# A change to a kernel

A Trainium2 kernel in raw Bass. Each change is traced through the code before it is run; then its result is given, and at the end why.

## The inputs

From the reference program:

~~~python
D_MODEL = 1024
BATCH = 1
SEQ = 512
DEPTH = 2
DEC_BATCH = 8
DEC_SEQ = 1
PAST_LEN = 2048
PAGE_SIZE = 128
N_A_LAYERS = DEPTH // 2
N_B_LAYERS = DEPTH - N_A_LAYERS
D_FF = 2816
HG_HEADS = 8
HG_DK = D_MODEL // HG_HEADS
HG_DV = D_MODEL // HG_HEADS
HG_CHUNK = 64
MLA_HEADS = 8
QK_NOPE = 128
QK_ROPE = 64
V_HEAD = 128
KV_RANK = 256
Q_RANK = 384
ROPE_THETA = 10000.0
Q_BLOCK = 128
EPS = 1e-6
SM_SCALE = (QK_NOPE + QK_ROPE) ** -0.5
kernel_name = 'hgrn2_mla_yoco_macaron_step'
_drawn_inputs = setup_inputs
def setup_inputs(seed: int = 0) -> dict:
    key = jax.random.key(seed)
    ks = iter(jax.random.split(key, 40))
    D = D_MODEL
    n_pages = PAST_LEN // PAGE_SIZE
    n_pool = (DEC_BATCH * n_pages * 5) // 4
    def nrm(shape, scale):
        return scale * jax.random.normal(next(ks), shape, jnp.float32)
    def gain(shape):
        return 1.0 + nrm(shape, 0.02)
    page_table = jax.random.permutation(next(ks), n_pool)[: DEC_BATCH * n_pages]
    page_table = page_table.reshape(DEC_BATCH, n_pages).astype(jnp.int32)
    return {
        'x_prompt': nrm((BATCH, SEQ, D), 1.0),
        'x_sample': nrm((DEC_BATCH, DEC_SEQ, D), 1.0),
        'c_prompt': nrm((BATCH, D), 1.0),
        'c_sample': nrm((DEC_BATCH, D), 1.0),
        'state_hgrn': nrm((N_A_LAYERS, DEC_BATCH, HG_HEADS, HG_DK, HG_DV), 0.5),
        'cache_ckv': nrm((n_pool, PAGE_SIZE, KV_RANK), 1.0),
        'cache_krope': nrm((n_pool, PAGE_SIZE, QK_ROPE), 1.0),
        'page_table': page_table,
        'w_ada': nrm((DEPTH, D, 9 * D), 0.5 * D ** -0.5),
        'b_ada': nrm((DEPTH, 9 * D), 0.02),
        'g_norm': gain((DEPTH, 3, D)),
        'w_ffn_gu': nrm((DEPTH, 2, D, 2 * D_FF), D ** -0.5),
        'w_ffn_down': nrm((DEPTH, 2, D_FF, D), D_FF ** -0.5),
        'hg_w_in': nrm((N_A_LAYERS, D, 4 * D), D ** -0.5),
        'hg_lb': nrm((N_A_LAYERS + 1, D), 0.5),
        'hg_g_out': gain((N_A_LAYERS, D)),
        'hg_w_out': nrm((N_A_LAYERS, D, D), D ** -0.5),
        'kv_w_ada': nrm((D, 2 * D), 0.5 * D ** -0.5),
        'kv_b_ada': nrm((2 * D,), 0.02),
        'kv_g_norm': gain((D,)),
        'kv_w_down': nrm((D, KV_RANK + QK_ROPE), D ** -0.5),
        'kv_g_latent': gain((KV_RANK,)),
        'kv_w_uk': nrm((KV_RANK, MLA_HEADS, QK_NOPE), KV_RANK ** -0.5),
        'kv_w_uv': nrm((KV_RANK, MLA_HEADS, V_HEAD), KV_RANK ** -0.5),
        'q_w_down': nrm((N_B_LAYERS, D, Q_RANK), D ** -0.5),
        'q_g_norm': gain((N_B_LAYERS, Q_RANK)),
        'q_w_up': nrm((N_B_LAYERS, Q_RANK, MLA_HEADS, QK_NOPE + QK_ROPE), Q_RANK ** -0.5),
        'attn_w_out': nrm((N_B_LAYERS, MLA_HEADS * V_HEAD, D), (MLA_HEADS * V_HEAD) ** -0.5),
        'g_final': gain((D,)),
    }
def setup_inputs(seed=0):
    import zlib
    import numpy as np
    out = dict(_drawn_inputs(seed))
    spreads = {}
    factors = {'cache_ckv': 5.157,
     'cache_krope': 8.0,
     'g_norm': 3.114,
     'hg_g_out': 8.0,
     'kv_g_norm': 8.438,
     'kv_g_latent': 8.012,
     'q_g_norm': 8.0,
     'g_final': 2.732,
     'kv_b_ada': 2.759}
    for name, (base, spread) in spreads.items():
        noise = np.random.default_rng([zlib.crc32(name.encode()), seed]).standard_normal(out[name].shape)
        drawn = base * np.exp(spread * noise) if base else spread * noise
        out[name] = __import__('jax').numpy.asarray(drawn.astype(out[name].dtype))
    for name, factor in factors.items():
        out[name] = (out[name] * factor).astype(out[name].dtype)
    return out
~~~

## The kernel

This version passes the check below. Parts that the changes do not touch are left out, as marked.

~~~python
from contextlib import ExitStack, contextmanager
import concourse.bass as bass
from concourse import mybir
F32 = mybir.dt.float32
F32R = mybir.dt.float32r
U32 = mybir.dt.uint32
I32 = mybir.dt.int32
ALU = mybir.AluOpType
ACT = mybir.ActivationFunctionType
AX_X = mybir.AxisListType.X
P = 128
D = 1024
KD = D // P
NP = 512
NS = 8
NT = NP + NS
HT = NT // 2
NX = NT + 2
HIDDEN = (slice(0, HT), slice(HT, NT))
# ... lines 20 to 24 left out
H = 8
# ... lines 26 to 36 left out
RAW = 4
AHEAD = 2
SLOT = 2048
LAND = 64
ADA_K = 2
ADA_S = KD // ADA_K
# ... lines 43 to 45 left out
C_L0, C_KV, C_L1 = 0, 72, 88
NMOD = 160
V_NORM, V_FINAL, V_KVN, V_LAT, V_Q, V_HG, V_LB = 0, 48, 56, 64, 66, 69, 77
NVEC = 93
# ... lines 50 to 53 left out
ADA_FIRST = 2
LATE = 26
ADA_ROUNDS = {(0, 0): (3, 2), (0, 1): (3, 2), (1, 0): (3, 0), (1, 1): (0, 0)}
def _stream():
    def ffn(l, j):
        out = []
# ... lines 60 to 67 stand in the diff
class Tally:
    def __init__(self):
        self.n, self.per, self.i = {}, {}, None
    def add(self, key, by=1):
        self.n[key] = self.n.get(key, 0) + by
    def at(self, key, extra=0, times=1):
        v = self.n.get(key, 0) * times + extra
        if self.i is not None and self.per.get(key, 0):
            return self.i * (self.per[key] * times) + v
        return v
# ... lines 78 to 82 left out
    def loop(self, eng, count, per):
        before = dict(self.n)
# ... lines 85 to 88 left out
        for k in list(self.n):
            step = self.n[k] - before.get(k, 0)
# ... lines 91 to 115 stand in the diff
def build(nc, a, y_prompt, y_sample, st_prompt, st_sample, ckv_prompt, kr_prompt, ckv_sample, kr_sample):
    ctx = ExitStack()
    with ctx:
        at = [(nc.sbuf_base + 63) // 64 * 64]
# ... lines 120 to 136 left out
        def sem(name):
            return ctx.enter_context(nc.semaphore(name))
        x = place("x", [P, KD, NT])
        hn = at[0]
        hn_hi = place("hn_hi", [P, KD, NX], F32R)
        hn_lo = place("hn_lo", [P, KD, NX], F32R)
# ... lines 143 to 146 left out
        bias = place("bias", [P, NMOD])
        vec = place("vec", [P, NVEC])
# ... lines 149 to 156 left out
        ones = place("ones", [P, P])
        eps = place("eps", [P, 1])
# ... lines 159 to 168 left out
        idx = place("idx", [P, NS], I32)
# ... lines 170 to 183 left out
        sq = place("sq", [P, 2, NT])
        root = place("root", [P, NT])
        rstd = place("rstd", [P, NT])
        tn = place("tn", [P, 2, NT])
        ar = at[0] = scr + 16704
        end = nc.sbuf_usable_end
# ... lines 190 to 201 left out
        (og, gg, qs, fg, kk, vv), e3 = group(
            ar, ("og", [P, H, NT], F32), ("gg", [P, H, NT], F32), ("qs", [P, 2, NT], F32), ("fg", [P, 2, NT], F32),
            ("kk", [P, 2, NT], F32), ("vv", [P, 2, NT], F32))
        (sgs, s1), e19 = group(scr, ("sgs", [P, 2, NT], F32), ("s1", [P, NT], F32))
        sgx, s2 = sgs[:, 0, :], sgs[:, 1, :]
        (attn, vn, kn_n, tot), e4 = group(
# ... lines 208 to 214 stand in the diff
            after_hnb, ("z", [P, QK, NT], F32), ("zr", [P, NT], F32), ("nat", [P, 2, KV + ROPE], F32))
# ... lines 216 to 247 left out
        pair = [ps[:, 2 * b:2 * b + 2, 0:HT] for b in range(3)]
        def two(ap):
            return ap.rearrange("p (h n) -> p h n", h=2)
# ... lines 251 to 257 left out
        slot_used = sem("slot_multiplied")
# ... lines 259 to 268 left out
        chain = sem("vector_step")
# ... lines 270 to 273 left out
        sq_done = sem("squares_made")
        stats_done = sem("squares_summed")
        root_done = sem("root_taken")
        x_root_s = sem("sample_root_taken")
        amod_done = sem("modulation_ready")
# ... lines 279 to 285 stand in the diff
        up_read = sem("up_chunk_read")
        hid_done = sem("hidden_chunk_split")
        res_done = sem("residual_chunk_multiplied")
        x_upd = sem("x_chunk_updated")
# ... lines 290 to 294 left out
        i_read = sem("i_chunk_read")
        q_ready = sem("recurrent_query_ready")
        v_ready = sem("recurrent_value_ready")
        g_ready = sem("recurrent_gate_ready")
        g_read = sem("g_chunk_read")
        fk_done = sem("forget_and_key_made")
        att_done = [sem(f"att_bank_multiplied{j}") for j in range(2)]
        att_read = [sem(f"att_bank_read{j}") for j in range(2)]
# ... lines 303 to 361 left out
        ada_v = [a["w_ada"][l].rearrange("(k p) n -> p k n", p=P) for l in range(2)]
        kvada_v = a["kv_w_ada"].rearrange("(k p) n -> p k n", p=P)
# ... lines 364 to 367 left out
        hgo_v = a["hg_w_out"][0].rearrange("(k p) n -> p k n", p=P)
# ... lines 369 to 379 left out
        def _(sp):
# ... lines 381 to 389 left out
            def columns(view, col, width, k0=0, kn=KD):
                h = (kn + 1) // 2
                def loads(w):
                    d = w[:, 0:kn * width].rearrange("p (k n) -> p k n", k=kn)
                    return [(d[:, 0:h, :], view[:, k0:k0 + h, bass.ds(col, width)]),
                            (d[:, h:kn, :], view[:, k0 + h:k0 + kn, bass.ds(col, width)])]
                return slot(loads)
# ... lines 397 to 401 left out
            def ada(view, col, s):
                columns(view, col, D, ADA_K * s, ADA_K)
# ... lines 404 to 424 left out
            def hgrn_project(h, g0):
                def loads(w):
                    d = w.rearrange("p (k g n) -> p k g n", k=KD, g=2)
                    return [(d[:, :, g, :], hg_v[:, :, g0 + g, bass.ds(h * P, P)]) for g in range(2)]
                slot(loads)
# ... lines 430 to 432 left out
            ffn(0, 0, ada_v[0], ADA_FIRST * D)
            for g in range(2):
# ... lines 435 to 452 stand in the diff
                             kvd_v[:, :, KV:KV + ROPE]) for s in range(2)])
            ffn(1, 0, ada_v[1], 6 * D)
# ... lines 455 to 563 left out
        def _(pe):
            T = Tally()
            def split():
                T.add("lo")
                pe.wait_ge(split_done, T.at("lo"))
            def slabs(kn, width):
                b = T.n.get("slot", 0) % RAW
                return (w_hi[:, b, 0:kn * width].rearrange("p (k n) -> p k n", k=kn),
                        w_lo[b][:, 0:kn * width].rearrange("p (k n) -> p k n", k=kn))
# ... lines 573 to 579 left out
            def tile(m, halves, wh, wl, xh, xl, start, stop):
                for t in range(2):
                    mm = passes(m, t, halves[t], wh, wl, xh, xl, start, stop)
                return mm
            def chunk(m, halves, hi, lo, col, xh, xl, kn):
                for k in range(kn):
                    mm = tile(m, halves, hi[:, k, col:col + P], lo[:, k, col:col + P], xh[:, k, :], xl[:, k, :],
                              k == 0, k == kn - 1)
                return mm
# ... lines 589 to 607 left out
            def ada_comb():
                pe.wait_ge(rows_copied, T.at("ada"))
                if T.n.get("comb", 0) or T.i is not None:
                    pe.wait_ge(mods_added, T.at("comb"))
                for j in range(2):
                    mm = pe.transpose(ps[:, 7, j * P:(j + 1) * P], rows[:, j * P:(j + 1) * P], ident)
                mm.then_inc(comb_done, 1)
                T.add("comb")
# ... lines 616 to 632 left out
            def fresh_pair(hi, lo, xh, xl, stats, released=None):
# ... lines 634 to 654 left out
                ends = []
                for m in range(2):
                    c = slice(m * P, (m + 1) * P)
                    for k in range(KD):
# ... lines 659 to 672 stand in the diff
                pe.wait_ge(gate_read, T.at("up", 1))
                if first:
                    pe.wait_ge(x_upd, T.at("res", 1))
# ... lines 676 to 715 left out
            def ffn(l, j, xh, xl, hid, stats=True):
                due = False
                for half, mn in ((0, MFA), (1, MFB)):
# ... lines 719 to 737 left out
                    T.add("hid", mn)
# ... lines 739 to 760 stand in the diff
                    pe.wait_ge(att_read[b], T.at(f"att{b}", 1))
                    T.add("att")
                    T.add(f"att{b}")
                    return ps[:, 4 + b, :], att_done[b]
                for kind, j, n in events:
# ... lines 766 to 772 left out
                    elif kind == "tiles":
                        for idx in range(j, j + n):
                            c, k = divmod(idx, KD)
                            hi, lo = slabs(KD, 2 * P)
                            if k == 0:
# ... lines 778 to 787 left out
                                else:
                                    pe.wait_ge(f_read, T.at("proj", 1))
                            col = (c % 2) * P
                            mm = tile(c % 2, NORMED, hi[:, k, col:col + P], lo[:, k, col:col + P], hn_hi[:, k, :],
                                      hn_lo[:, k, :], k == 0, k == 7)
                            if k == 7:
                                mm.then_inc(slot_used if c % 2 else proj_mid, 1)
                                if c % 2:
# ... lines 796 to 807 stand in the diff
                        pe.wait_ge(fk_done, T.at("head", 1))
                        pe.wait_ge(q_ready, T.at("head", 1))
                        for c in range(4):
                            mm = pe.transpose(out[:, c * P:(c + 1) * P], vv[:, q, c * P:(c + 1) * P], ident)
                        mm.then_inc(done, 1)
# ... lines 813 to 840 left out
                    elif kind == "out":
# ... lines 842 to 849 left out
                        mm.then_inc(done, 1)
                    elif kind == "outs":
                        out, done = att()
                        pe.wait_ge(ss_done, T.at("head", 3, 2))
# ... lines 854 to 880 stand in the diff
            pe.transpose(ps[:, 5, 0:NVEC], vrow[:], ident[0:NVEC, 0:NVEC])
            pe.transpose(ps[:, 5, 128:128 + C_L1], brow0[:], ident[0:C_L1, 0:C_L1])
# ... lines 883 to 895 left out
            for _ in range(ADA_FIRST):
                for s in range(ADA_S):
                    ada(s)
# ... lines 899 to 912 stand in the diff
            pe.wait_ge(x_upd, T.at("res", 1))
            z_end, slot_end = fresh_pair(hi, lo, hn_hi, hn_lo, True, (x_upd, T.at("res", 2)))
            z_end.then_inc(z_done, 1)
            slot_end.then_inc(slot_used, 1)
# ... lines 917 to 1143 left out
                    mm = pe.matmul(o, wl, ol_hi[:, r, :, h], start=False, stop=(r == 1))
# ... lines 1145 to 1151 stand in the diff
                s, n = (slice(t * P, (t + 1) * P), P) if t < 4 else (slice(NP, NT), NS)
# ... lines 1153 to 1171 left out
        def _(act):
# ... lines 1173 to 1186 left out
            def ada(slab):
                split_hi()
                if slab == ADA_S - 1:
                    act.wait_ge(slot_used, T.at("slot", 1))
                    if T.n.get("ada", 0) or T.i is not None:
                        act.wait_ge(comb_done, T.at("ada"))
                    act.activation(rows[:], ps[:, 6, 0:ADA_W], ACT.Copy).then_inc(rows_copied, 1)
                    T.add("ada")
                T.add("slot")
# ... lines 1196 to 1206 left out
            def x_square(c, wait=None):
                if wait is not None:
                    act.wait_ge(*wait)
                if c >= 2:
                    act.wait_ge(xsq_added, T.at("xn", c - 1, KD - 1))
                act.activation(sq[:, c % 2, :], x[:, c, :], ACT.Square).then_inc(xsq_done, 1)
            def updated(c):
                return x_upd, T.at("res", 3 + c)
# ... lines 1215 to 1220 left out
            def scaled(c, xh):
                if c == 0:
                    act.wait_ge(amod_done, T.at("norm", 1))
                    T.add("norm")
                act.activation(xh[:, c, 0:NP], x[:, c, 0:NP], ACT.Copy, scale=amod[:, c, 0:1]).then_inc(aff_done, 1)
# ... lines 1226 to 1255 left out
            def out_projection(xh):
                for c in range(0, KD, 2):
                    split_hi()
                    T.add("slot")
                    for n in (c, c + 1):
# ... lines 1261 to 1266 stand in the diff
                    T.add("att")
                    T.add(f"att{b}")
                    return ps[:, 4 + b, :], att_done[b], T.at(f"att{b}"), att_read[b]
                for kind, j, n in events:
                    if kind in ("tiles", "fresh"):
                        if j in (0, LATE) or n == 16:
                            split_hi()
                        for c in range(4):
# ... lines 1275 to 1290 left out
                            else:
                                act.wait_ge(g_read, T.at("proj", 1))
                                act.wait_ge(q_ready, T.at("proj", 1))
                                hn = 0 if h is None else h + 1
                                act.activation(sgx.unsqueeze(1), gg[:, bass.ds(hn, 1), :], ACT.Sigmoid, bias=bcol[:, 4:5]
# ... lines 1296 to 1305 stand in the diff
                        act.activation(vn[:].rearrange("p c k -> p (c k)"), src, ACT.Copy).then_inc(read, 1)
                    elif kind == "kt":
                        src, done, count, read = att()
                        act.wait_ge(done, count)
                        act.activation(kn_n[:].rearrange("p c k -> p (c k)"), src, ACT.Copy).then_inc(read, 1)
                    elif kind == "outer":
                        src, done, count, read = att()
# ... lines 1313 to 1317 left out
                        mm.then_inc(read, 1)
                    elif kind == "out":
                        src, done, count, read = att()
                        act.wait_ge(done, count)
                        act.activation(og[:, bass.ds(h, 1), 0:NP], src.unsqueeze(1), ACT.Copy).then_inc(read, 1)
# ... lines 1323 to 1355 stand in the diff
            for _ in range(AHEAD):
                split_hi()
# ... lines 1358 to 1361 left out
            act.activation(vec[:], ps[:, 5, 0:NVEC], ACT.Copy).then_inc(start_c, 1)
# ... lines 1363 to 1371 left out
            for c in range(KD):
                x_square(c, (x_placed, KD + 1))
# ... lines 1374 to 1386 stand in the diff
                act.activation(dst, dst, ACT.Identity, bias=bcol[:, n % 3:n % 3 + 1]).then_inc(z_ready, 1)
            split_hi()
# ... lines 1389 to 1416 left out
            def att():
                b = T.n.get("att", 0) % 2
                T.add("att")
                T.add(f"att{b}")
                return ps[:, 4 + b, :], att_done[b], T.at(f"att{b}"), att_read[b]
# ... lines 1422 to 1509 left out
        def _(dve):
            T = Tally()
            def link(ins):
                ins.then_inc(chain, 1)
                T.add("chain")
                dve.wait_ge(chain, T.at("chain"))
# ... lines 1516 to 1540 left out
            def ada_slot():
                split_lo()
                T.add("slot")
            def split_act(src, hi, lo, done=None):
                link(dve.tensor_copy(hi, src))
                ins = dve.tensor_tensor(lo, src, hi, ALU.subtract)
                if done is not None:
                    ins.then_inc(done, 1)
# ... lines 1549 to 1556 left out
            def make_gate(base, factor):
                dve.wait_ge(mods_added, T.at("comb"))
                if T.n.get("res", 0):
                    dve.wait_ge(x_upd, T.at("res", 2, 2))
                link(dve.tensor_scalar(gate[:], mods[:, base:base + KD, :].rearrange("p c s -> p (c s)"), factor, None,
                                       ALU.mult))
# ... lines 1563 to 1572 left out
            def scaled(c, xh, xl):
                dve.wait_ge(aff_done, T.at("hn", c + 1))
                dve.scalar_tensor_tensor(xl[:, c, 0:NP], x[:, c, 0:NP], amod[:, c, 0:1], xh[:, c, 0:NP], ALU.mult,
                                         ALU.subtract).then_inc(hn_done, 1)
# ... lines 1577 to 1582 left out
            def norm(xh, xl):
                T.add("xn")
                dve.wait_ge(x_root_s, T.at("xn"))
                link(dve.reciprocal(rs8[:], root8[:]))
                samples(xh, xl)
                dve.wait_ge(x_root, T.at("xn"))
                dve.reciprocal(rstd[:, 0:NP], root[:, 0:NP])
                link(dve.memset(rstd[:, NP:NT], 1.0))
            def column(n, m):
                return dve.tensor_copy(bcol[:, n:n + 1], ps[:, 2 * m + 1, HT:HT + 1])
            def hidden(m, hid, col=None, fresh=None):
# ... lines 1594 to 1607 left out
                dve.tensor_tensor(two(hf[:]), pair[1], two(rstd[:]), ALU.mult).then_inc(up_read, 1)
                dve.wait_ge(up_read, T.at("up", 2))
                dve.wait_ge(silu_done, T.at("up", 1))
                link(dve.scalar_tensor_tensor(hf[:], hf[:], bcol[:, 2 + b:3 + b], sg[:, b, :], ALU.add, ALU.mult))
# ... lines 1612 to 1619 stand in the diff
                xc = x[:, bass.ds(c, 1), :]
                g0 = gate[:, bass.ds(c * SEQS, 1)]
                link(dve.tensor_tensor(t9[:, m, 0:NS], pair[m][:, 1, HT - NS:HT], gate[:, bass.ds(c * SEQS + 1, NS)],
# ... lines 1623 to 1628 left out
            def prepared(c, xh, xl):
                add_square(c)
                if xh is not None:
                    scaled(c, xh, xl)
# ... lines 1633 to 1647 left out
            def ffn(l, j, gate_base, hid, fresh=None, following=None, col=0):
                due = None
                for half, mn in ((0, MFA), (1, MFB)):
# ... lines 1651 to 1665 left out
                    else:
                        modulation(*following)
# ... lines 1668 to 1673 stand in the diff
                xh, xl = following[2:]
# ... lines 1675 to 1684 left out
            def hgrn_step(events, q, h, hnext, ada_col=None):
                def att():
                    b = T.n.get("att", 0) % 2
                    T.add("att")
                    T.add(f"att{b}")
                    return ps[:, 4 + b, :], att_done[b], T.at(f"att{b}"), att_read[b]
                for kind, j, n in events:
                    if kind in ("tiles", "fresh"):
# ... lines 1693 to 1721 left out
                    elif kind == "finish":
# ... lines 1723 to 1726 left out
                        elif j == 1:
# ... lines 1728 to 1730 left out
                            dve.tensor_scalar(kk[:, 1 - q, :], s2, ub, None, ALU.mult).then_inc(fk_done, 1)
                        else:
                            dve.wait_ge(act_part, T.at("proj", 2, 2))
                            g = gg[:, bass.ds(hnext, 1), :]
# ... lines 1735 to 1744 stand in the diff
                        src, done, count, read = att()
                        dve.wait_ge(done, count)
# ... lines 1747 to 1779 left out
                    elif kind == "outer":
# ... lines 1781 to 1783 left out
                        if j == 0:
                            dve.wait_ge(ss_in[q], T.at(f"head{q}", 16, 16))
                        for b in range(4):
                            t = 4 * j + b
                            ins = dve.scalar_tensor_tensor(ss[:, q, t, :], ss[:, q, t, :], fg[:, q, NP + t:NP + t + 1],
                                                           kvo[:, b, :], ALU.mult, ALU.add)
# ... lines 1790 to 1813 stand in the diff
                link(dve.reciprocal(tn[:, 1, :], root[:]))
# ... lines 1815 to 1818 left out
            dve.sem_inc(up_read, 1)
# ... lines 1820 to 1849 left out
            for c in range(KD):
                if c < KD - 1:
                    add_square(c)
# ... lines 1853 to 1866 stand in the diff
                    dve.wait_ge(z_done, 1 + 2 * (n // 3))
                else:
                    dve.wait_ge(slot_used, T.at("slot", 1))
# ... lines 1870 to 1908 left out
            def att():
                b = T.n.get("att", 0) % 2
                T.add("att")
                T.add(f"att{b}")
                return ps[:, 4 + b, :], att_done[b], T.at(f"att{b}"), att_read[b]
# ... lines 1914 to 2057 left out
_OUTS = [(1, NP, D), (NS, 1, D), (1, 1, H, P, P), (1, NS, H, P, P), (1, NP, KV), (1, NP, ROPE), (NS, 1, KV),
# ... lines 2059 to 2095 left out
    outs = [nc.dram_tensor(f"out_{i}", s, _mybir.dt.float32, kind="ExternalOutput").ap() for i, s in enumerate(_OUTS)]
# ... lines 2097 to 2099 left out
~~~

## The check

Each version is built for the chip and then run in the instruction-level simulator with its race detector on. The run must end, and the outputs must be finite and agree with the reference within bounds. A version can fail by a data race, a semaphore race, a deadlock, NaN or inf, wrong values, a read of memory that it has not written, or a refusal by the build. The simulator fills memory that was never written with NaN and refuses most reads of bytes that still belong to an earlier tile. The race detector takes semaphore waits and drains, with what follows from them, as order. Queue order serves between TensorE's matmuls and transposes, except in the row-tile case below; on another engine it does not order a compute instruction's write after an earlier compute instruction's read, whatever the distance. It also counts as data races, when nothing orders them, two engines on one PSUM bank and 32-partition quadrant, reads included; two matmuls from different row tiles of one tiling mode into one bank and quadrant; and two Pool instructions in which different Q7 cores both read or both write the same 16 partitions, the cores being counted from each operand's start partition. A wait on an engine's compute instruction covers its earlier compute instructions. Most reads of SBUF or PSUM bytes last written under another tensor's name are refused, padding included.

## Change 1, to the kernel above

~~~diff
--- before.py
+++ after.py
@@ -60,8 +60,8 @@
         for mn, rounds in zip((MFA, MFB), ADA_ROUNDS[l, j]):
             out += [SLOT, 0] * (ADA_S * rounds) + [SLOT] * (mn - ADA_S * rounds) + [mn // 2 * 256] * 8
         return out
-    hgrn = [SLOT, 0, 0, SLOT, 0, 0] + [SLOT, 0, SLOT, 0] * 7 + [0] * 2
-    return ([0] * (ADA_S * ADA_FIRST) + ffn(0, 0) + hgrn + [SLOT] * 4 + ffn(0, 1) + [SLOT, KD * P] + ffn(1, 0)
+    hgrn = [SLOT, 0, 0, SLOT, 0, 0] + [SLOT, 0, SLOT, 0] * 8
+    return ([0] * (ADA_S * ADA_FIRST) + ffn(0, 0) + hgrn + [SLOT] * 2 + ffn(0, 1) + [SLOT, KD * P] + ffn(1, 0)
             + [SLOT, KD * P] + [QK * 384, RK * 256, RK * 256] * 4 + [RK * D] + [SLOT] * 4 + ffn(1, 1))
 STREAM = _stream()
 SLOTS = len(STREAM)
@@ -91,25 +91,26 @@
             assert step == per.get(k, 0), (k, step, per.get(k, 0))
             self.n[k] = before.get(k, 0) + count * step
         self.per = {}
-def hgrn_events(project, slab=None):
-    t = (lambda a, n: [("tiles", a, n)]) if project else (lambda a, n: [])
-    ada = (lambda j: [("ada", slab + j, 0)]) if slab is not None else (lambda j: [])
-    comb = (lambda j: [("comb", j, 0)]) if slab == ADA_S - 2 else (lambda j: [])
+def hgrn_events(slab, normed=True):
+    t = lambda a, n: [("tiles", a, n)]
     g = lambda kind, j=0: [(kind, j, 0)]
-    fin = (lambda c: [("finish", c, 0)]) if project else (lambda c: [])
-    return (g("vt") + t(0, 3) + g("level", 0) + t(3, 3) + g("level", 1) + t(6, 3) + g("level", 2) + fin(0) + t(9, 3)
-            + g("level", 3) + t(12, 2) + g("outer", 0) + t(14, 2) + ada(0) + g("level", 4) + fin(1) + t(16, 2)
-            + g("level", 5) + t(18, 2) + g("outer", 1) + t(20, 2) + g("level", 6) + t(22, 2) + g("level", 7)
-            + t(24, 2) + g("kt") + t(26, 2) + g("state") + t(28, 2) + g("out") + t(30, 2) + ada(1)
-            + g("outs") + comb(0) + fin(3))
+    ada = lambda j: g("ada", slab + j)
+    norm = lambda kind: g(kind) if normed else []
+    comb = g("comb") if slab == ADA_S - 2 else []
+    return (g("vt") + t(0, 3) + g("level", 0) + t(3, 3) + g("level", 1) + t(6, 3) + g("level", 2) + g("finish", 0)
+            + t(9, 3) + g("level", 3) + t(12, 2) + g("outer", 0) + t(14, 2) + ada(0) + g("level", 4) + g("finish", 1)
+            + norm("square") + t(16, 2) + g("level", 5) + t(18, 2) + g("outer", 1) + t(20, 2) + g("level", 6) + t(22, 2)
+            + norm("stat") + g("level", 7) + t(24, 2) + g("outs", normed) + g("kt") + t(26, 2) + g("state") + norm("invert")
+            + t(28, 2) + g("out") + t(30, 2) + ada(1) + comb + g("finish", 3) + norm("apply") + g("end"))
 def last_events():
-    events, out, h = hgrn_events(False), [], 0
-    for e in events:
-        out.append(e)
-        if e[0] in ("level", "outer") and h < H - 1:
-            out.append(("norm", h, 0))
-            h += 1
-    return out + [("norm", n, 0) for n in range(h, H + 1)]
+    t = lambda a, n: [("first_out", a, n)]
+    g = lambda kind, j=0: [(kind, j, 0)]
+    return (g("vt") + t(0, 2) + g("level", 0) + t(2, 2) + g("level", 1) + t(4, 2) + g("level", 2) + t(6, 2)
+            + g("level", 3) + t(8, 2) + g("outer", 0) + t(10, 2) + g("level", 4) + g("square", 1) + t(12, 2) + g("level", 5)
+            + t(14, 2) + g("ada", 2) + g("outer", 1) + t(16, 2) + g("level", 6) + t(18, 2) + g("stat") + g("level", 7)
+            + g("outs", True) + t(20, 2) + g("kt") + t(22, 2) + g("state") + g("invert") + g("out") + g("apply")
+            + t(24, 2) + g("end") + g("square", 2) + t(26, 2) + g("stat") + g("stats") + g("invert") + g("apply", 2) + t(28, 4)
+            + g("ada", 3) + g("comb"))
 def project_events():
     return [("fresh", 0, 16), ("finish", 0, 0), ("ada", 0, 0), ("ada", 1, 0), ("finish", 1, 0), ("tiles", 16, 16),
             ("ada", 2, 0), ("ada", 3, 0), ("comb", 0, 0), ("finish", 3, 0)]
@@ -208,7 +209,6 @@
             scr + 8448, ("attn", [P, NP], F32), ("vn", [P, 4, P], F32), ("kn_n", [P, 4, P], F32),
             ("tot", [P, NP], F32))
         (o_hi, o_lo), _ = group(ar, ("o_hi", [P, H, NT], F32R), ("o_lo", [P, H, NT], F32R))
-        norm_root, norm_t = [kk[:, 0, :], vv[:, 0, :]], [qs[:, 0, :], fg[:, 0, :]]
         (ss,), e5 = group(lat, ("ss", [P, 2, NS, P], F32))
         (kvo, st), e6 = group(e5, ("kvo", [P, 4, P], F32), ("st", [P, 4, P], F32))
         (z, zr, nat), e7 = group(
@@ -279,7 +279,11 @@
         aff_done = sem("modulated_chunk")
         hn_done = sem("hn_chunk_split")
         hs_done = sem("hn_samples_split")
+        head_sq = sem("head_squared")
+        head_root = sem("head_root_taken")
+        head_root_s = sem("head_sample_root_taken")
         head_hi = sem("head_normed")
+        o_part = sem("out_chunk_multiplied")
         silu_done = sem("gate_silu_taken")
         gate_done = sem("gate_chunk_multiplied")
         gate_read = sem("gate_chunk_read")
@@ -435,18 +439,17 @@
                 hgrn_project(0, 2 * g)
                 ada(ada_v[0], 7 * D, 2 * g)
                 ada(ada_v[0], 7 * D, 2 * g + 1)
-            for n, (view, col) in enumerate(((ada_v[0], 8 * D), (kvada_v, 0), (kvada_v, D))):
-                for q in range(2):
-                    for g in range(2):
-                        hgrn_project(2 * n + q + 1, 2 * g)
-                        ada(view, col, 2 * q + g)
+            turns = [(ada_v[0], 8 * D), (kvada_v, 0), (kvada_v, D), (ada_v[1], 0)]
+            for h in range(1, H):
+                for g in range(2):
+                    hgrn_project(h, 2 * g)
+                    view, col = turns[(h - 1) // 2]
+                    ada(view, col, 2 * ((h - 1) % 2) + g)
             for g in range(2):
-                hgrn_project(7, 2 * g)
-                ada(ada_v[1], 0, g)
-            for s in range(2, ADA_S):
-                ada(ada_v[1], 0, s)
-            for m in range(4):
-                columns(hgo_v, m * 256, 256)
+                columns(hgo_v, g * 512, 512, 0, 4)
+                ada(ada_v[1], 0, 2 + g)
+            for g in range(2):
+                columns(hgo_v, g * 512, 512, 4, 4)
             ffn(0, 1, ada_v[1], D)
             columns(kvd_v, 0, 256)
             slot(lambda w: [(w[:, 0:KD * P].rearrange("p (k n) -> p k n", k=KD)[:, :, s * ROPE:(s + 1) * ROPE],
@@ -659,14 +662,6 @@
                         mm = passes(m, 1, NORMED[1], hi[:, k, c], lo[:, k, c], xh[:, k, :], xl[:, k, :], k == 0, k == KD - 1)
                     ends.append(mm)
                 return ends
-            def out_pair(hi, lo, xh, xl):
-                for k in range(KD):
-                    pe.wait_ge(head_hi, k + 1)
-                    ends = []
-                    for m in range(2):
-                        c = slice(m * P, (m + 1) * P)
-                        ends.append(tile(m, HIDDEN, hi[:, k, c], lo[:, k, c], xh[:, k, :], xl[:, k, :], k == 0, k == KD - 1))
-                return ends
             def hidden(xh, xl, fresh=False, combine=False, first=False, stats=True):
                 hi, lo = slabs(KD, 2 * P)
                 split()
@@ -739,22 +734,39 @@
                     down(mn // 2, hid)
                 if due:
                     ada_comb()
-            def out_projection(xh, xl, fresh):
+            def out_projection(xh, xl):
                 for s in range(4):
                     hi, lo = slabs(KD, 256)
                     split()
-                    if fresh and s == 0:
-                        pe.wait_ge(x_upd, T.at("res", 2))
-                        ends = out_pair(hi, lo, xh, xl)
                     for m in range(2):
-                        if fresh and s == 0:
-                            mm = ends[m]
-                        else:
-                            pe.wait_ge(x_upd, T.at("res", m + 1))
-                            mm = chunk(m, HIDDEN, hi, lo, m * P, xh, xl, KD)
-                        mm.then_inc(slot_used if m else res_done, 1)
+                        pe.wait_ge(x_upd, T.at("res", m + 1))
+                        chunk(m, HIDDEN, hi, lo, m * P, xh, xl, KD).then_inc(slot_used if m else res_done, 1)
                     T.add("slot")
                     T.add("res", 2)
+            def out_tile(c, k, k0):
+                hi, lo = slabs(4, 512)
+                if k == k0:
+                    if c % 4 == 0:
+                        split()
+                    pe.wait_ge(x_upd, T.at("res", c + 1))
+                col = (c % 4) * P
+                mm = tile(c % 2, HIDDEN, hi[:, k - k0, col:col + P], lo[:, k - k0, col:col + P], o_hi[:, k, :], o_lo[:, k, :],
+                          k == k0, k == k0 + 3)
+                if k == k0 + 3:
+                    mm.then_inc(slot_used if c % 4 == 3 else o_part, 1)
+                    if c % 4 == 3:
+                        T.add("slot")
+            def second_out():
+                for c in range(2):
+                    for k in range(4, 7):
+                        out_tile(c, k, 4)
+                pe.wait_ge(head_hi, H)
+                for c in range(2):
+                    out_tile(c, 7, 4)
+                for c in range(2, KD):
+                    for k in range(4, KD):
+                        out_tile(c, k, 4)
+                T.add("res", KD)
             def hgrn_step(events, q, first):
                 def att():
                     b = T.n.get("att", 0) % 2
@@ -796,12 +808,29 @@
                                     T.add("slot")
                                 if c == 3:
                                     T.add("proj")
-                    elif kind == "norm":
-                        hgrn_norm(j)
+                    elif kind == "first_out":
+                        for idx in range(j, j + n):
+                            c, k = divmod(idx, 4)
+                            if idx == 0:
+                                pe.wait_ge(i_read, T.at("proj"))
+                                pe.wait_ge(head_hi, 4)
+                            if idx == 4:
+                                pe.wait_ge(g_read, T.at("proj"))
+                            out_tile(c, k, 0)
+                            if idx == 31:
+                                T.add("res", KD)
                     elif kind == "ada":
                         ada(j)
                     elif kind == "comb":
                         ada_comb()
+                    elif kind == "stat":
+                        pe.wait_ge(head_sq, T.at("ns", 1))
+                        out, done = att()
+                        pe.matmul(out, ones[:], s1[:, 0:NP], start=True, stop=True).then_inc(done, 1)
+                        T.add("ns")
+                    elif kind == "stats":
+                        out, done = att()
+                        pe.matmul(out[:, 0:NS], ones[:], s1[:, NP:NT], start=True, stop=True).then_inc(done, 1)
                     elif kind == "vt":
                         out, done = att()
                         pe.wait_ge(v_ready, T.at("head", 1))
@@ -854,27 +883,11 @@
                         for b in range(NS):
                             mm = pe.matmul(out[:, b:b + 1], ss[:, q, b, :], qs[:, q, NP + b:NP + b + 1],
                                            start=True, stop=True)
+                        if j:
+                            mm = pe.matmul(out[:, NS:2 * NS], ones[:], s1[:, NP:NT], start=True, stop=True)
                         mm.then_inc(done, 1)
+                    elif kind == "end":
                         T.add("head")
-            def hgrn_norm(h):
-                if h == H:
-                    pe.wait_ge(root_done, T.at("root"))
-                    return
-                pe.wait_ge(sq_done, T.at("sq", 1))
-                if h == 0:
-                    pe.wait_ge(i_read, T.at("proj"))
-                    pe.wait_ge(g_read, T.at("proj"))
-                if h >= 2:
-                    pe.wait_ge(root_done, T.at("root", -1))
-                for t in range(2):
-                    mm = pe.matmul(pair[h % 2][:, t, :], ones[:], sq[:, h % 2, t * HT:(t + 1) * HT], start=True, stop=True)
-                mm.then_inc(stats_done, 1)
-                T.add("sq")
-                T.add("root")
-                if h < 2:
-                    ada(2 + h)
-                if h == 1:
-                    ada_comb()
             pe.wait_ge(s_in, 16 * 13)
             for c in range(KD):
                 pe.transpose(ps[:, 4, c * SEQS:(c + 1) * SEQS], cr[:, c * P:(c + 1) * P], ident[0:SEQS, 0:SEQS])
@@ -899,14 +912,14 @@
                 ada_comb()
             ffn(0, 0, hn_hi, hn_lo, hidden_a)
             hgrn_step(project_events(), 1, True)
-            per = {"slot": 8, "lo": 4, "ada": 1, "comb": 1, "proj": 2, "att": 30, "att0": 15, "att1": 15, "level": 16,
-                   "head": 2}
+            hgrn_step(hgrn_events(0, False), 0, False)
+            per = {"slot": 8, "lo": 4, "ada": 1, "comb": 1, "proj": 2, "att": 32, "att0": 16, "att1": 16, "level": 16,
+                   "head": 2, "ns": 2}
             with T.loop(pe, 3, per):
-                for q in range(2):
-                    hgrn_step(hgrn_events(True, 2 * q), q, False)
-            hgrn_step(hgrn_events(True, 0), 0, False)
+                for q in (1, 0):
+                    hgrn_step(hgrn_events(2 * q), q, False)
             hgrn_step(last_events(), 1, False)
-            out_projection(o_hi, o_lo, True)
+            second_out()
             ffn(0, 1, hn_hi, hn_lo, hidden_a)
             hi, lo = slabs(KD, 256)
             split()
@@ -1145,7 +1158,7 @@
             mm.then_inc(slot_used, 1)
             T.add("slot")
             pe.wait_ge(os_split, 1)
-            out_projection(hn_hi, hn_lo, False)
+            out_projection(hn_hi, hn_lo)
             ffn(1, 1, hnb_hi, hnb_lo, hidden_b)
             def turn_y(w):
                 half, t = divmod(w, 5)
@@ -1261,6 +1274,14 @@
                         x_square(n, updated(n))
                         scaled(n, xh)
                 T.add("res", KD)
+            def second_out(xh):
+                for c in range(KD):
+                    if c % 4 == 0:
+                        split_hi()
+                        T.add("slot")
+                    x_square(c, updated(c))
+                    scaled(c, xh)
+                T.add("res", KD)
             def hgrn_step(events, q, h):
                 def att():
                     b = T.n.get("att", 0) % 2
@@ -1296,10 +1317,34 @@
                                                ).then_inc(act_part, 1)
                                 T.add("slot")
                                 T.add("proj")
-                    elif kind == "norm":
-                        hgrn_norm(j)
+                    elif kind == "first_out":
+                        if j in (0, 24):
+                            split_hi()
+                        if j in (14, 28):
+                            T.add("slot")
                     elif kind == "ada":
                         ada(j)
+                    elif kind == "square":
+                        act.wait_ge(fk_done, T.at("proj", 0 if j else 1))
+                        if j == 2:
+                            act.wait_ge(head_hi, H - 1)
+                            for b in range(2):
+                                act.wait_ge(att_read[b], T.at(f"att{b}", 1))
+                        act.activation(s1[:].unsqueeze(1), og[:, bass.ds(h if j == 2 else h - 1, 1), :], ACT.Square
+                                       ).then_inc(head_sq, 1)
+                        T.add("ns")
+                    elif kind == "stat":
+                        src, done, count, read = att()
+                        act.wait_ge(done, count)
+                        act.activation(s2[:, 0:NP], src, ACT.Sqrt, scale=1.0 / P, bias=eps[:, 0:1]).then_inc(read, 1)
+                        b0 = (T.n["att"] - 1) % 2
+                        act.wait_ge(read, T.at(f"att{b0}", 1))
+                        act.sem_inc(head_root, 1)
+                    elif kind == "stats":
+                        src, done, count, read = att()
+                        act.wait_ge(done, count)
+                        act.activation(s2[:, NP:NT], src[:, 0:NS], ACT.Sqrt, scale=1.0 / P, bias=eps[:, 0:1]
+                                       ).then_inc(head_root_s, 1)
                     elif kind == "vt":
                         src, done, count, read = att()
                         act.wait_ge(done, count)
@@ -1323,33 +1368,17 @@
                     elif kind == "outs":
                         src, done, count, read = att()
                         act.wait_ge(done, count)
+                        if j:
+                            act.activation(s2[:, NP:NT], src[:, NS:2 * NS], ACT.Sqrt, scale=1.0 / P, bias=eps[:, 0:1]
+                                           ).then_inc(head_root_s, 1)
                         act.activation(og[:, bass.ds(h, 1), NP:NT], src[:, 0:NS].unsqueeze(1), ACT.Copy).then_inc(read, 1)
                         b0 = (T.n["att"] - 1) % 2
                         act.wait_ge(read, T.at(f"att{b0}", 1))
                         act.sem_inc(outs_read, 1)
+                    elif kind == "end":
                         T.add("head")
                     elif kind in ("level", "state"):
                         att()
-            def hgrn_norm(h):
-                if h in (0, H - 1):
-                    act.wait_ge(att_read[0], T.at("att0", 1))
-                    act.wait_ge(att_read[1], T.at("att1", 1))
-                if h == 0:
-                    act.wait_ge(g_ready, T.at("proj"))
-                if h < H:
-                    if h >= 2:
-                        act.wait_ge(stats_done, T.at("sq", -1))
-                    act.activation(sq[:, h % 2, :], og[:, h, :], ACT.Square).then_inc(sq_done, 1)
-                    T.add("sq")
-                if h >= 1:
-                    g = h - 1
-                    act.wait_ge(stats_done, T.at("sq", 0 if h == H else -1))
-                    if g >= 2:
-                        act.wait_ge(head_hi, g - 1)
-                    act.activation(two(norm_root[g % 2]), pair[g % 2], ACT.Sqrt, scale=1.0 / P, bias=eps[:, 0:1]
-                                   ).then_inc(root_done, 1)
-                if h < 2:
-                    ada(2 + h)
             act.sem_inc(gate_read, 1)
             for j in range(2):
                 act.sem_inc(att_read[j], 1)
@@ -1374,13 +1403,13 @@
                 scaled(c, hn_hi)
             ffn(0, 0, hn_hi)
             hgrn_step(project_events(), 1, None)
-            per = {"slot": 8, "split": 8, "ada": 1, "proj": 2, "att": 30, "att0": 15, "att1": 15, "head": 2}
+            hgrn_step(hgrn_events(0, False), 0, 0)
+            per = {"slot": 8, "split": 8, "ada": 1, "proj": 2, "att": 32, "att0": 16, "att1": 16, "head": 2, "ns": 2}
             with T.loop(act, 3, per) as i:
-                for q in range(2):
-                    hgrn_step(hgrn_events(True, 2 * q), q, i * 2 + q)
-            hgrn_step(hgrn_events(True, 0), 0, 6)
+                for q in (1, 0):
+                    hgrn_step(hgrn_events(2 * q), q, i * 2 + (2 - q))
             hgrn_step(last_events(), 1, 7)
-            out_projection(hn_hi)
+            second_out(hn_hi)
             ffn(0, 1, hn_hi)
             def biased(n, dst):
                 act.wait_ge(z_read, n + 1)
@@ -1612,8 +1641,10 @@
                 split_act(hf[:], hi, lo, hid_done)
                 T.add("up")
                 T.add("slot")
-            def residual(c, m):
-                if m == 0:
+            def residual(c, m, done=None):
+                if done is not None:
+                    dve.wait_ge(*done)
+                elif m == 0:
                     dve.wait_ge(res_done, T.at("res", 1))
                 else:
                     dve.wait_ge(slot_used, T.at("slot", 1))
@@ -1668,6 +1699,27 @@
                         down(True, *following[2:])
                 if due is not None:
                     add_mods(due)
+            def out_chunk(c):
+                if c % 4 < 3:
+                    T.add("part")
+                    residual(c, c % 2, (o_part, T.n["part"]))
+                else:
+                    residual(c, 1)
+                    T.add("slot")
+                if c == KD - 1:
+                    T.add("res", KD // 2)
+            def second_out(*following):
+                modulation(*following)
+                xh, xl = following[2:]
+                for c in range(KD):
+                    if c % 4 == 0:
+                        split_lo()
+                    out_chunk(c)
+                    if c % 2 == 0:
+                        if c:
+                            prepared(c - 1, xh, xl)
+                        prepared(c, xh, xl)
+                scaled(KD - 1, xh, xl)
             def out_projection(gate_base, *following):
                 make_gate(gate_base, 1.0)
                 modulation(*following)
@@ -1735,10 +1787,33 @@
                             dve.scalar_tensor_tensor(g, g, bcol[:, 4:5], sgx.unsqueeze(1), ALU.add, ALU.mult
                                                      ).then_inc(g_ready, 1)
                             T.add("proj")
-                    elif kind == "norm":
-                        hgrn_norm(j)
+                    elif kind == "first_out":
+                        if j == 0:
+                            make_gate(C_L0 + 40, 1.0)
+                        if j in (6, 10):
+                            split_lo(int(j == 10))
+                        elif j == 24:
+                            split_lo()
+                        for c in range(KD):
+                            if j <= 4 * c + 3 < j + n:
+                                out_chunk(c)
                     elif kind == "ada":
                         ada_slot()
+                    elif kind in ("stat", "stats"):
+                        att()
+                    elif kind == "invert":
+                        dve.wait_ge(head_root, T.at("ns", 1))
+                        dve.reciprocal(s2[:, 0:NP], s2[:, 0:NP])
+                    elif kind == "apply":
+                        n = h if j == 2 else h - 1
+                        dve.wait_ge(head_root_s, T.at("ns", 1))
+                        link(dve.reciprocal(s2[:, NP:NT], s2[:, NP:NT]))
+                        head = bass.ds(n, 1)
+                        link(dve.tensor_tensor(s1[:].unsqueeze(1), og[:, head, :], s2.unsqueeze(1), ALU.mult))
+                        link(dve.scalar_tensor_tensor(s1[:].unsqueeze(1), s1[:].unsqueeze(1), vec[:, bass.ds(n + V_HG, 1)],
+                                                      gg[:, head, :], ALU.mult, ALU.mult))
+                        split_act(s1[:].unsqueeze(1), o_hi[:, head, :], o_lo[:, head, :], head_hi)
+                        T.add("ns")
                     elif kind == "comb":
                         add_mods(ada_col)
                     elif kind == "level":
@@ -1790,24 +1865,9 @@
                         ins.then_inc(ss_done, 1)
                     elif kind in ("vt", "kt", "out", "outs"):
                         att()
-                        if kind == "outs":
-                            T.add("head")
-                            T.add(f"head{q}")
-            def hgrn_norm(h):
-                if h < 2:
-                    ada_slot()
-                if h >= 1:
-                    g = h - 1
-                    dve.wait_ge(root_done, T.at("root", g + 1))
-                    link(dve.reciprocal(rstd[:], norm_root[g % 2]))
-                    link(dve.tensor_tensor(norm_t[0], og[:, g, :], rstd[:], ALU.mult))
-                    link(dve.scalar_tensor_tensor(norm_t[1], norm_t[0], vec[:, V_HG + g:V_HG + g + 1],
-                                                  gg[:, g, :], ALU.mult, ALU.mult))
-                    split_act(norm_t[1], o_hi[:, g, :], o_lo[:, g, :], head_hi)
-                if h == 1:
-                    add_mods(C_L1)
-                if h == H:
-                    T.add("root", H)
+                    elif kind == "end":
+                        T.add("head")
+                        T.add(f"head{q}")
             def small_norm(chunks, n, gain, hi, lo):
                 dve.wait_ge(root_done, T.at("root", 1))
                 T.add("root")
@@ -1853,14 +1913,14 @@
                 scaled(c, hn_hi, hn_lo)
             ffn(0, 0, C_L0 + 16, hidden_a, (hn_hi, hn_lo), (C_L0 + 24, V_NORM + 8, hn_hi, hn_lo), C_L0 + 8 * ADA_FIRST)
             hgrn_step(project_events(), 1, None, 0, C_L0 + 56)
-            per = {"slot": 8, "split": 8, "hi": 4, "comb": 1, "proj": 2, "att": 30, "att0": 15, "att1": 15, "head": 2,
-                   "head0": 1, "head1": 1, "chain": 24}
+            hgrn_step(hgrn_events(0, False), 0, 0, 1)
+            per = {"slot": 8, "split": 8, "hi": 4, "comb": 1, "proj": 2, "att": 32, "att0": 16, "att1": 16, "head": 2,
+                   "head0": 1, "head1": 1, "ns": 2, "chain": 32}
             with T.loop(dve, 3, per) as i:
-                for q in range(2):
-                    hgrn_step(hgrn_events(True, 2 * q), q, i * 2 + q, i * 2 + (q + 1), i * 8 + (C_L0 + 64))
-            hgrn_step(hgrn_events(True, 0), 0, 6, 7)
-            hgrn_step(last_events(), 1, 7, None)
-            out_projection(C_L0 + 40, C_L0 + 48, V_NORM + 16, hn_hi, hn_lo)
+                for q in (1, 0):
+                    hgrn_step(hgrn_events(2 * q), q, i * 2 + (2 - q), i * 2 + (3 - q), i * 8 + (C_L0 + 64))
+            hgrn_step(last_events(), 1, 7, None, C_L1)
+            second_out(C_L0 + 48, V_NORM + 16, hn_hi, hn_lo)
             ffn(0, 1, C_L0 + 64, hidden_a, (hn_hi, hn_lo), (C_KV, V_KVN, hn_hi, hn_lo), C_L1 + 8)
             def latent(n, dst, m):
                 if m == 0 and n in (0, 3):
~~~

### Trace

1. Hunks in order.
- STREAM: `hgrn` pattern repeated 8 times; `[SLOT] * 4` for the out weights becomes `[SLOT] * 2`.
- `hgrn_events` / `last_events`: head normalisation moves into the steps ("square", "stat", "invert", "apply"), and "outs" moves before "kt". The last step gains "first_out" tiles, a second stat and "stats".
- `norm_root` and `norm_t` removed; semaphores `head_sq`, `head_root`, `head_root_s`, `o_part` added.
- SP: weight order changed. The out weights come as 512 columns by 4 k chunks, two slots in the last step and two after.
- PE: `out_tile` and `second_out` into `pair[0]`, `pair[1]`; "stat" and "stats" into banks 4/5; loop order q = 1, 0.
- ACT: `second_out`, "first_out", "square", "stat", "stats"; "outs" also takes a root.
- DVE: `residual(..., done)`, `out_chunk`, `second_out`, "invert", "apply"; `per` has chain 32.

2. Slots. Is the stream in step? The last step takes hgo, ada, hgo, ada, and `second_out` takes two more hgo slots. PE closes the first hgo slot at idx 15 inside `t(14, 2)`, then runs `ada(2)`. It closes the second at idx 31 inside `t(28, 4)`, then runs `ada(3)`. ACT does `T.add("slot")` at j = 14 and 28, matching both. ACT splits at 0, ada, 24, ada: four splits for four slots, running `AHEAD` slots ahead. In step.

3. Loop counts. A normed step has vt 1, levels 8, outer 2, stat 1, outs, kt, state, out: 16 atts, so 32 per trip agrees with `per`. The unnormed step has 15. "apply" links 3 times plus once in `split_act`, which is 4; two per trip give 24 + 8 = 32 for chain. The asserts hold. Heads are i*2+1 and i*2+2, so 1..6, with 0 before and 7 after. `comb` occurs with slab 2 at q = 1, giving columns 64, 72, 80 and then C_L1. Consistent.

4. Scratch s1 and s2. Can "square" overwrite s1 early? ACT waits `fk_done` at proj + 1, which DVE raises after the previous apply and after its own read of s2. In the last step the second square also waits `head_hi` 7. PE reads s1 only after `head_sq`. Invert is not linked, but the linked reciprocal after it in "apply" has its completion waited for, and that wait covers invert. The ACT and DVE writers of s1 and s2 in the "tiles" branch are in lines left out, so their order after the apply is not judged.

5. Does o_hi destroy live data? `o_hi` and `o_lo` start at `ar`, so o_hi[n] covers og[n] and o_lo[n] covers gg[n]. "apply" reads og[n] and gg[n] in linked instructions before `split_act` writes them, and later heads lie elsewhere. PE reads the operands after `head_hi` 4 and later 8. The names agree.

6. PE against residuals. `out_tile` waits `x_upd` at `res + c + 1`. By `updated(c)`, `x_upd` starts 2 ahead, so this means chunk c - 2 is updated and its bank is free. PE adds `T.add("res", KD)` at idx 31 and again in `second_out`: 16 in all. DVE runs `out_chunk` for c = 0..7 twice and adds `KD // 2` each time, 8 pairs in all. `o_part` counts 3 per four chunks on both sides. PE and DVE agree that x receives 16 updates.

7. Does ACT count the same? `updated(c)` returns `x_upd, T.at("res", 3 + c)`. ACT's "first_out" branch holds only `split_hi()` and `T.add("slot")`; there is no `T.add("res", KD)`. `second_out` on ACT adds KD once, at its end. With R the res count before the last step, `x_upd` stands at R + 2 then and R + 10 after the first pass. The second update of chunk c brings it to R + 11 + c. ACT in `second_out` waits only for R + 3 + c: 3 for c = 0, 6 for c = 3, 10 for c = 7 above R. All of these are met by the first pass alone.

8. Could something else hold ACT back? For c = 0, `x_square(0, updated(0))` reads x[:, 0, :] after `split_hi` and that met wait. DVE's second write of x[0] follows PE's `second_out` tiles. ACT's earlier wait in `ada(3)` on `slot_used` covers PE's work only up to its ada matmuls, issued before `second_out`. `scaled(0)` waits `amod_done`, which DVE raises in `modulation`, ahead of its `out_chunk(0)`. `xsq_added` guards only c >= 2, so it cannot order the read of x[0]. Nor does DVE's `residual` wait for an ACT square: its waits are `o_part` or `slot_used`. The ACT read of x[0] and the DVE second-pass write of x[0] are therefore unordered. They are different engines, and the Trainium skill's overview says engines run in parallel and synchronise only through semaphores. This is a data race on SBUF x.

9. Could the residual skip `x_upd` in the first pass, making ACT's count right? The tail of `residual` is left out. However, PE's first pass at c = 2..7 waits for R + 3 .. R + 8, which only those updates can raise, and the second pass waits for R + 8 + c + 1. The first pass must increment it.

10. Remaining: ACT "stats" increments `head_root_s` but never `read`. The atts total 15 + 96 + 18 = 129, so stats is index 128, on bank 4 (b = 0). `att_read[0]` then ends one short of `att0 + 1`. A later PE att of the same form on that bank would wait for ever. That PE code is left out, and it lies after `ffn(0, 1)`, so it comes later than step 8.

11. Weighing. The ACT count 8 short at `second_out` is visible in printed lines, and it leaves the ACT reads of x unordered with DVE's second updates. The missing `att_read` increment would hang the kernel later, in the attention part. The race is met first. The forecast is a data race on x between ACT's square or scale and DVE's residual.

Verdict before the run: it fails with a data race (chance of passing: 4 in 100).

### Result

The version failed with a data race.

~~~text
RaceCondition: Single-core race (core 0)
WRITE(x_49) without proper synchronization with prior op READ(x_49) which is Activation instruction #297, but this WRITE is only synchronized with Activation instructions through #295.
Prior Instruction I-16458 : ACT Activation wait:S[modulation_ready]>=3 out=[dt.float32r@hn_hi_50_set:[[4176, 128], [1, 512]]] in=[dt.float32@x_49_set:[[4160, 128], [1, 512]], 0, dt.float32@amod_64_set:[[72, 128], [1, 1]], 0] func=ActivationFunctionType.Copy  update:S[modulated_chunk]++1
Current Instruction I-18828 : DVE TensorScalarPtr wait:S[vector_step]>=216 out=[dt.float32@x_49_set:[[4160, 128], [1, 260]]] in=[dt.float32@ps_set:[[4096, 128], [1, 260]], dt.float32@gate_65_set:[[72, 128], [1, 1]], dt.float32@x_49_set:[[4160, 128], [1, 260]]] op0=AluOpType.mult reverse0=False op1=AluOpType.add reverse1=False apply_transpose=False is_tensor_scalar_addr=False is_scalar_tensor_tensor=True is_tensor_tensor_scan=False negate_second_output=False 
~~~

## Trying a fix

Steps 7 and 8 found it: I-16458 is ACT's `scaled(0)` reading x, I-18828 DVE's second `residual(0)` writing it; ACT's `res` is 8 short. Two sibling miscounts: step 10's missing `read`, and `res_done`, never raised by `out_tile` although DVE adds 8 to `res`.

~~~diff
--- before.py
+++ after.py
@@ -754,5 +754,5 @@
                           k == k0, k == k0 + 3)
                 if k == k0 + 3:
-                    mm.then_inc(slot_used if c % 4 == 3 else o_part, 1)
+                    mm.then_inc((res_done, o_part, res_done, slot_used)[c % 4], 1)
                     if c % 4 == 3:
                         T.add("slot")
@@ -1323,4 +1323,6 @@
                         if j in (14, 28):
                             T.add("slot")
+                        if j == 28:
+                            T.add("res", KD)
                     elif kind == "ada":
                         ada(j)
@@ -1345,5 +1347,8 @@
                         act.wait_ge(done, count)
                         act.activation(s2[:, NP:NT], src[:, 0:NS], ACT.Sqrt, scale=1.0 / P, bias=eps[:, 0:1]
-                                       ).then_inc(head_root_s, 1)
+                                       ).then_inc(read, 1)
+                        b0 = (T.n["att"] - 1) % 2
+                        act.wait_ge(read, T.at(f"att{b0}", 1))
+                        act.sem_inc(head_root_s, 1)
                     elif kind == "vt":
                         src, done, count, read = att()
@@ -1701,12 +1706,13 @@
                     add_mods(due)
             def out_chunk(c):
-                if c % 4 < 3:
+                if c % 4 == 1:
                     T.add("part")
-                    residual(c, c % 2, (o_part, T.n["part"]))
+                    residual(c, 1, (o_part, T.n["part"]))
                 else:
-                    residual(c, 1)
+                    residual(c, c % 2)
+                if c % 4 == 3:
                     T.add("slot")
-                if c == KD - 1:
-                    T.add("res", KD // 2)
+                if c % 2:
+                    T.add("res")
             def second_out(*following):
                 modulation(*following)
~~~

ACT then waits for R + 11 + c, the second update of each chunk. Even chunks raise `res_done` once per pair, 8 in all, matching DVE's 8 additions, so `ffn(0, 1)` should not wait for ever. `stats` now gives bank 4 its missing read. The risk is in left-out code: 129 bank turns, an odd number, change which of banks 4 and 5 the attention part starts on, and scratch may still race. Chance of passing: 66 in 100.

The patched version passed the check.

The run confirms the patched version as a whole, on the simulator and not on a chip. It does not show that either of the other two corrections (the `res_done` posts, in two hunks, and the `read` increment of `stats`) was needed, since no run tested them alone; that a later `residual` would wait for `res_done` rests on left-out calls. The patch cures the race by making ACT wait for the second updates, and gives up no part of the change.

## Why change 1 failed

The deciding rule is the code's own count: a wait whose value an earlier pass already reaches orders nothing after the later pass. Before the change the output projection updated x in one pass, so a single `T.add("res", KD)` on ACT sufficed. By the rule from the overview that step 8 cites, a chip would be harmed too: ACT could square and scale an x that lacks half of the output projection.

The trace in hindsight. The forecast was right. Steps 7 and 8 decided it, and the arithmetic of step 7 recounts correctly. Step 8 rests partly on the left-out body of `modulation`.

Step 4 is false for the last step: "ACT waits `fk_done` at proj + 1, which DVE raises after the previous apply". There the code gives `0 if j else 1`, so proj + 0, raised before head 5's apply.

Step 5 is false where it says that PE reads the operands "after `head_hi` 4 and later 8". In `second_out` PE reads chunks 4 to 6 of `o_hi` and `o_lo` before `pe.wait_ge(head_hi, H)`. Those reads are ordered by the second "stat", which waits for a `head_sq` that ACT raises only after its wait for `head_hi` at H - 1.

Step 6 checked `o_part` and the updates of x but missed `res_done`, which the new passes did not post while DVE added 8 to `res`. In the patched version the even chunks post it. Step 10's missing `read` increment is supplied there as well. Neither hang was seen in a run.

To carry over. When one engine's updates of a buffer are split into two passes, recount each engine's private tally of the shared semaphore at the second pass. A wait whose value the first pass already reaches does not order what follows it after the second pass.
